# A change to a kernel

A Trainium2 kernel in Tile. Each change is traced through the code before it is run; then its result is given, and at the end why.

## The inputs

From the reference program:

~~~python
D_MODEL = 1024
BATCH = 1
SEQ = 256
DEPTH = 4
CHUNK = 64
Q_BLOCK = 128
N_MIXERS = 3
MLA_HEADS = 16
QK_NOPE = 64
QK_ROPE = 32
V_HEAD = 64
Q_LORA = 384
KV_LORA = 256
ROPE_THETA = 10000.0
CONV_WIDTH = 31
POOL_WINDOWS = (2, 4, 8, 16)
POOL_GROUPS = len(POOL_WINDOWS)
D_FF = 4 * D_MODEL
NORM_EPS = 1e-6
NEG_INF = -1e30
kernel_name = "hybrid_mla_conformer_pool_trunk"
_first_inputs = setup_inputs
_narrow_inputs = setup_inputs
~~~

The reference program's inputs, by name, type and shape:

~~~text
x: float32 [1, 256, 1024]
c: float32 [1, 1024]
positions: int32 [1, 256]
ada_w: float32 [4, 1024, 6144]
ada_b: float32 [4, 6144]
norm_g: float32 [4, 4, 1024]
mla_w_dq: float32 [2, 1024, 384]
mla_q_norm_g: float32 [2, 384]
mla_w_uq: float32 [2, 384, 1536]
mla_w_dkv: float32 [2, 1024, 288]
mla_kv_norm_g: float32 [2, 256]
mla_w_ukv: float32 [2, 256, 2048]
mla_w_o: float32 [2, 1024, 1024]
conv_w_pw1: float32 [1, 1024, 2048]
conv_b_pw1: float32 [1, 2048]
conv_w_dw: float32 [1, 31, 1024]
conv_b_dw: float32 [1, 1024]
conv_ln_g: float32 [1, 1024]
conv_ln_b: float32 [1, 1024]
conv_w_pw2: float32 [1, 1024, 1024]
conv_b_pw2: float32 [1, 1024]
pool_w: float32 [1, 4, 256, 256]
pool_b: float32 [1, 4, 256]
pool_scale: float32 [1, 1024]
ffn_w1: float32 [4, 1024, 4096]
ffn_w2: float32 [4, 4096, 1024]
~~~

## The kernel

This version passes the check below.

~~~python
import math
from contextlib import ExitStack
import numpy as np
import concourse.bass as bass
import concourse.tile as tile
from concourse import mybir
from concourse.masks import make_identity
from concourse._compat import with_exitstack
F32 = mybir.dt.float32
F32R = mybir.dt.float32r
I32 = mybir.dt.int32
BF16 = mybir.dt.bfloat16
AF = mybir.ActivationFunctionType
ALU = mybir.AluOpType
AX = mybir.AxisListType
PSUM = bass.MemoryType.PSUM
P = 128
D = 1024
S = 256
NT = S // P
KT = D // P
DEPTH = 4
HEADS = 16
NOPE = 64
ROPE = 32
VH = 64
QL = 384
KVL = 256
QKD = NOPE + ROPE
CHUNK = 64
CW = 31
EPS = 1e-6
NEG = -1e30
HG = 4
NG = HEADS // HG
NFC = 16
SCALE = 1.0 / math.sqrt(QKD)
NRAW = 5
NADA = 4
NHL = 6
GFREE = 2
CF = 15
@with_exitstack
def tile_trunk(ctx: ExitStack, tc: tile.TileContext, x, cT, pos, invf, ada_w, ada_bg,
               w_dkv, w_dq, q_g, kv_g, w_ukv, w_uq, w_o,
               w_pw1, b_pw1, w_dw, b_dw, ln_g, ln_b, w_pw2, b_pw2,
               pool_w, pool_b, pool_s, pool_band, w1, w2, out, nsub=2 * DEPTH):
    nc = tc.nc
    V = nc.vector
    A = nc.scalar
    G = nc.gpsimd
    T = nc.tensor
    cp = ctx.enter_context(tc.tile_pool(name="cp", bufs=1))
    raws = ctx.enter_context(tc.tile_pool(name="raws", bufs=NRAW))
    araws = ctx.enter_context(tc.tile_pool(name="araws", bufs=NADA))
    his = ctx.enter_context(tc.tile_pool(name="his", bufs=NHL))
    los = ctx.enter_context(tc.tile_pool(name="los", bufs=NHL))
    act = ctx.enter_context(tc.tile_pool(name="act", bufs=1))
    tmp = ctx.enter_context(tc.tile_pool(name="tmp", bufs=2))
    sm = ctx.enter_context(tc.tile_pool(name="sm", bufs=4))
    ps = ctx.enter_context(tc.tile_pool(name="ps", bufs=1, space=PSUM))
    dr = ctx.enter_context(tc.tile_pool(name="dr", bufs=3, space=bass.MemoryType.DRAM))
    def bank(tag, name):
        return ps.tile([P, 512], F32, tag=tag, name=name, bufs={"y": 4, "h": 3, "ada": 1}[tag])
    ctx.enter_context(tc.manual_schedule(engines={mybir.EngineType.SP}))
    ct_in = cp.tile([P, KT], F32, name="ct_in")
    nc.sync.dma_start(ct_in, cT)
    xs = cp.tile([P, NT, D], F32, name="xs")
    pos_sb = cp.tile([P, NT], I32, name="pos_sb")
    bg = cp.tile([P, 2, 512], F32, name="bg")
    G.memset(bg, 0.0)
    ident = cp.tile([P, P], F32, name="ident")
    make_identity(nc, ident)
    mhalf = cp.tile([P, 1], F32, name="mhalf")
    G.memset(mhalf, -0.5)
    ones_c = cp.tile([P, 32], F32, name="ones_c")
    G.memset(ones_c, 1.0)
    ones_f = cp.tile([33, P], F32, name="ones_f")
    G.memset(ones_f, 1.0)
    ones_r = cp.tile([1, P], F32R, name="ones_r")
    V.tensor_copy(ones_r, ones_f[0:1])
    c_act = cp.tile([P, KT, 32], F32, name="c_act")
    A.activation(c_act, ct_in.unsqueeze(2).to_broadcast([P, KT, 32]), AF.Silu)
    def rsqrt_eps(*ms):
        v = sm.tile([P, 1], F32, tag="v", name="v")
        if len(ms) == 3:
            e = sm.tile([P, 1], F32, tag="v", name="e")
            G.tensor_scalar(e, ms[0], ms[1], None, ALU.add)
            ms = (e, ms[2])
        if len(ms) == 1:
            G.tensor_scalar(v, ms[0], EPS, None, ALU.add)
        else:
            G.tensor_scalar(v, ms[0], ms[1], EPS, ALU.add, ALU.add)
        r = sm.tile([P, 1], F32, tag="r", name="r")
        gate["pow"] = G.tensor_tensor(r, v, mhalf, op=ALU.pow)
        return r
    def sq(src, n, acc):
        junk = tmp.tile([P, 512], BF16, tag="junk", name="junk", bufs=1)
        A.activation(junk[:, :src.shape[-1]], src, AF.Square, scale=1.0 / math.sqrt(n),
                     accum_out=acc)
    gate = {"act": None, "dve": None, "pool": None, "pe": None, "free": 0}
    def nosync(ins, behind):
        tc.add_manual_dep(ins.ins, behind.ins.name,
                          mybir.DependencyInfo(mybir.DependencyClass.NoSync,
                                               mybir.DependencyReason.DATA),
                          reason="after the chain")
    def after(ins, eng):
        if gate[eng] is not None and -12 < gate["free"] <= 0:
            nosync(ins, gate[eng])
    fetched = {}
    def fetch(src):
        raw = raws.tile([P, D], F32, tag="raw", name="raw")[0:src.shape[0], 0:src.shape[1]]
        nc.sync.dma_start(raw, src)
        fetched[(src.tensor.name, src.offset)] = raw
    def load(src, pre=None):
        o = (slice(0, src.shape[0]), slice(0, src.shape[1]))
        key = (src.tensor.name, src.offset)
        if key not in fetched:
            fetch(src)
        raw = fetched.pop(key)
        if pre is not None:
            pre(raw)
        h = his.tile([P, D], F32R, tag="hi", name="hi")[o]
        l = los.tile([P, D], F32R, tag="lo", name="lo")[o]
        after(A.copy(h, raw), "act")
        after(V.tensor_tensor(l, raw, h.bitcast(F32), op=ALU.subtract), "dve")
        gate["free"] -= 1
        return h, l
    rows = {}
    todo = [(i, g, k) for i in range(DEPTH) for g in (0, 2, 1) for k in range(KT)][KT:]
    nfetched = [0]
    units = []
    scope = [None]
    grp = {}
    def ada_fetch(n):
        for _ in range(n):
            if nfetched[0] == len(todo):
                return
            i, g, k = todo[nfetched[0]]
            nfetched[0] += 1
            raw = araws.tile([P, 2048], F32, tag="araw", name="araw")
            nc.sync.dma_start(raw, ada_w[i, g, k])
            units.append((i, g, k, raw))
            if k == 5:
                nc.sync.dma_start(bg[0:P:32], ada_bg[i, g])
    def ada(n, vec=False):
        for _ in range(n):
            if not units:
                ada_fetch(1)
            if not units:
                return
            i, g, k, raw = units.pop(0)
            if k == 0:
                grp.clear()
            if vec:
                ck = c_act[:, k, 0:1]
                first = "acc" not in grp
                if first:
                    grp["acc"] = scope[0].tile([P, 2048], F32, tag="acc", name="acc", bufs=1)
                acc = grp["acc"]
                for h in range(2):
                    sl = slice(D * h, D * h + D)
                    if first:
                        V.tensor_scalar(acc[:, sl], raw[:, sl], ck, None, ALU.mult)
                    else:
                        V.scalar_tensor_tensor(acc[:, sl], raw[:, sl], ck, acc[:, sl],
                                               op0=ALU.mult, op1=ALU.add)
            else:
                ada_mm(c_act[:, k, :], raw, k == KT - 1 and "acc" not in grp)
            if k == KT - 1:
                if "acc" in grp:
                    ada_mm(ones_c, grp["acc"], True)
                row = act.tile([P, 512], F32, tag=f"row{g}", name=f"row{g}",
                               bufs=2 if g == 1 else 1)
                V.tensor_tensor(row, grp["pt"], bg[:, 0], op=ALU.add)
                if g == 1:
                    V.tensor_tensor(row, row, bg[:, 1], op=ALU.mult)
                else:
                    V.scalar_tensor_tensor(row[64:], row[64:], 1.0, bg[64:, 1],
                                           op0=ALU.add, op1=ALU.mult)
                rows[(i, g)] = row
    def ada_mm(lhsT, raw, stop):
        first = "pt" not in grp
        if first:
            grp["pt"] = bank("ada", "adap")
        for j in range(4):
            mm = T.matmul(grp["pt"][32 * j:32 * j + 32, :], lhsT, raw[:, 512 * j:512 * j + 512],
                          start=first, stop=stop)
            if gate["pe"] is not None:
                nosync(mm, gate["pe"])
    def first_fetch(h):
        raw = []
        for q in range(4):
            raw.append(araws.tile([P, 2048], F32, tag="araw", name="araw"))
            nc.sync.dma_start(raw[q], ada_w[0, 0, 4 * h + q])
        return raw
    def first_sums(h, raw):
        pt = bank("ada" if h == 0 else "h", "adaf")
        for q in range(4):
            for kk in range(2):
                for j in range(2):
                    c0 = 1024 * kk + 512 * j
                    p0 = 64 * j + 32 * h
                    T.matmul(pt[p0:p0 + 32, :], c_act[:, 2 * q + kk, :], raw[q][:, c0:c0 + 512],
                             start=(q == 0 and kk == 0), stop=(q == 3 and kk == 1))
        return pt
    def first_rows(h, pt):
        row = rows[(0, 0)]
        s = slice(64 + 32 * h, 96 + 32 * h)
        V.tensor_tensor(row[s], pt[s], bg[s, 0], op=ALU.add)
        a = V.scalar_tensor_tensor(row[s], row[s], 1.0, bg[s, 1], op0=ALU.add, op1=ALU.mult)
        G.partition_broadcast(bct["a"][:, 512 * h:512 * h + 512], row[s.start:s.start + 1, :],
                              channels=P)
        s = slice(32 * h, 32 * h + 32)
        nosync(V.tensor_tensor(row[s], pt[s], bg[s, 0], op=ALU.add), a)
    bct = {}
    def bcast(tag, row, j):
        t = act.tile([P, D], F32, tag=f"bc_{tag}", name=f"bc_{tag}")
        for h in range(2):
            p0 = 32 * (2 * j + h)
            ins = G.partition_broadcast(t[:, 512 * h:512 * h + 512], row[p0:p0 + 1, :], channels=P)
            if tag == "g" and gate["pool"] is not None:
                nosync(ins, gate["pool"])
        bct[tag] = t
    def prep(row):
        bcast("a", row, 1)
        bct["sh"] = row
    def pieces(t):
        return [slice(0, 512), slice(512, 1024)] if t == 0 else \
            [slice(0, 512), slice(512, 768), slice(768, 1024)]
    def cols(ms):
        return [ms[:, n:n + 1] for n in range(ms.shape[-1])]
    def scaled(t):
        xa = tmp.tile([P, D], F32, tag="xa", name="xa")
        pcs = pieces(t)
        ms = sm.tile([P, 3], F32, tag="ms", name="ms")[:, 0:len(pcs)]
        for n, sl in enumerate(pcs):
            sq(xs[:, t, sl], D, ms[:, n:n + 1])
        for h in range(2):
            sl = slice(512 * h, 512 * h + 512)
            V.tensor_tensor(xa[:, sl], xs[:, t, sl], bct["a"][:, sl], op=ALU.mult)
        return xa, ms
    def shifts(h, tag):
        b = bank(tag, "hT_ps")
        for k in range(4):
            T.matmul(b[:, k * P:(k + 1) * P], bct["sh"][32 * h:32 * h + 1, k * P:(k + 1) * P],
                     ones_f[32 * h:32 * h + 1, :], start=(k == 0), stop=False,
                     skip_group_check=True)
        return b
    def prenorm_tok(t, xa, ms):
        r = rsqrt_eps(*cols(ms))
        dg = tmp.tile([P, P], F32, tag="dg", name="dg")
        A.activation(dg, ident, AF.Copy, scale=r)
        bs = []
        for h in range(2):
            b = shifts(h, "y" if t and h else "h")
            for k in range(4):
                kk = 4 * h + k
                mm = T.matmul(b[:, k * P:(k + 1) * P], xa[:, kk * P:(kk + 1) * P], dg,
                              start=False, stop=True, skip_group_check=True)
                if t:
                    gate["pe"] = mm
            bs.append(b.rearrange("p (k t) -> p k t", k=4))
        return bs
    def split_sink():
        hi = act.tile([P, KT, S], F32R, tag="hT_hi", name="hT_hi")
        lo = act.tile([P, KT, S], F32R, tag="hT_lo", name="hT_lo")
        def fill(t, h, b):
            for k0, nk in ((0, 2), (2, 2)) if t and not h else ((0, 4),):
                o = (slice(None), slice(4 * h + k0, 4 * h + k0 + nk), slice(t * P, (t + 1) * P))
                bk = b[:, k0:k0 + nk]
                gate["act"] = A.copy(hi[o], bk)
                gate["dve"] = V.tensor_tensor(lo[o], bk, hi[o].bitcast(F32), op=ALU.subtract)
            gate["free"] = GFREE
        class Sink:
            prepare = staticmethod(scaled)
            bs = {}
            def chain(self, t, xa, ms):
                self.bs[t] = prenorm_tok(t, xa, ms)
            def finish(self, t):
                for h, b in enumerate(self.bs.pop(t)):
                    fill(t, h, b)
        Sink.fill = staticmethod(fill)
        return Sink(), hi, lo
    def start(sink):
        rows[(0, 0)] = bct["sh"] = act.tile([P, 512], F32, tag="row0", name="row0")
        bct["a"] = act.tile([P, D], F32, tag="bc_a", name="bc_a")
        xas, dgs = [], []
        def sums(t):
            ms = sm.tile([P, 3], F32, tag="ms", name="ms")[:, 0:2]
            for n in range(2):
                sq(xs[:, t, 512 * n:512 * n + 512], D, ms[:, n:n + 1])
            r = rsqrt_eps(*cols(ms))
            dg = tmp.tile([P, P], F32, tag="dg", name="dg")
            A.activation(dg, ident, AF.Copy, scale=r)
            dgs.append(dg)
            xas.append(tmp.tile([P, D], F32, tag="xa", name="xa"))
        def channels(h, pt):
            first_rows(h, pt)
            sl = slice(512 * h, 512 * h + 512)
            for t in range(NT):
                xa = V.tensor_tensor(xas[t][:, sl], xs[:, t, sl], bct["a"][:, sl], op=ALU.mult)
            for t in range(NT):
                b = shifts(h, "h")
                for k in range(4):
                    kk = 4 * h + k
                    gate["pe"] = T.matmul(b[:, k * P:(k + 1) * P], xas[t][:, kk * P:(kk + 1) * P],
                                          dgs[t], start=False, stop=True, skip_group_check=True)
                sink.fill(t, h, b.rearrange("p (k t) -> p k t", k=4))
            return xa
        def down_weights(a, b):
            for src, w in ((w_dkv, KVL + ROPE), (w_dq, QL)):
                for k in range(a, b, 2):
                    fetch(src[0].rearrange("p k n -> p (k n)")[:, w * k:w * (k + 2)])
        nc.sync.dma_start(xs[:, 0], x[0])
        nc.sync.dma_start(bg[0:P:32], ada_bg[0, 0])
        rope_tables()
        sums(0)
        raw = first_fetch(0)
        nc.sync.dma_start(xs[:, 1], x[1])
        down_weights(0, 4)
        sums(1)
        pt = first_sums(0, raw)
        raw = first_fetch(1)
        down_weights(4, 8)
        xa = channels(0, pt)
        channels(1, first_sums(1, raw))
        gate.update(act=None, dve=xa, free=0)
    def small_loads():
        nc.sync.dma_start(qgs, q_g.rearrange("j p k -> p j k"))
        nc.sync.dma_start(kgs, kv_g.rearrange("j p k -> p j k"))
        for nm, src in (("b1", b_pw1), ("bd", b_dw), ("lg", ln_g), ("lb", ln_b)):
            nc.sync.dma_start(vecs[nm], src[0])
        nc.sync.dma_start(wd, w_dw[0])
    def postnorm(t, ys, last=False):
        pcs = pieces(t)
        ms = sm.tile([P, 3], F32, tag="ms", name="msy")[:, 0:len(pcs)]
        vs = []
        for n, sl in enumerate(pcs):
            h = sl.start // 512
            hs = slice(sl.start - 512 * h, sl.stop - 512 * h)
            if hs.start == 0:
                v = tmp.tile([P, 512], F32, tag="v", name="v", bufs=3)
            sq(ys[h][:, hs], D, ms[:, n:n + 1])
            V.tensor_tensor(v[:, hs], ys[h][:, hs], bct["g"][:, sl], op=ALU.mult)
            vs.append(v[:, hs])
        r = rsqrt_eps(*cols(ms))
        for sl, v in zip(pcs, vs):
            V.scalar_tensor_tensor(xs[:, t, sl], v, r, xs[:, t, sl], op0=ALU.mult, op1=ALU.add)
            if last:
                nc.sync.dma_start(out[t, :, sl], xs[:, t, sl])
    def boundary(ys, sink, units):
        ada(units)
        for t in range(NT):
            if ys is not None:
                postnorm(t, ys[t], last=sink is None)
            if sink is not None:
                p = sink.prepare(t)
                if t == 1:
                    sink.finish(0)
                sink.chain(t, *p)
        if sink is not None:
            sink.finish(1)
            gate["pool"] = gate["pow"]
    def mm3(o, ah, al, bh, bl, start, stop):
        T.matmul(o, ah, bh, start=start, stop=False, skip_group_check=True)
        T.matmul(o, ah, bl, start=False, stop=False, skip_group_check=True)
        return T.matmul(o, al, bh, start=False, stop=stop, skip_group_check=True)
    def colblock(src, hh, hl, name):
        parts = [load(src[p]) for p in range(2)]
        b = bank("h", name)
        for p, (wh, wl) in enumerate(parts):
            for k in range(4):
                kk = 4 * p + k
                for f in range(2):
                    s = slice(k * 256 + f * P, k * 256 + f * P + P)
                    mm3(b[:, 256 * f:256 * f + 256], wh[:, s], wl[:, s], hh[:, kk], hl[:, kk],
                        start=(kk == 0 and f == 0), stop=(kk == KT - 1))
        return b
    def rowblock(srcs, lh, ll, y, first, last):
        parts = [load(s_) for s_ in srcs]
        ks = range(len(parts))
        if last:
            order = [(k, t, ns) for t in range(NT) for ns in pieces(t) for k in ks]
        else:
            order = [(k, t, ns) for k in ks for t in range(NT) for ns in pieces(0)]
        for k, t, ns in order:
            wh, wl = parts[k]
            ts = slice(t * P, (t + 1) * P)
            n = ns.start // 512
            mm = mm3(y[t][n][:, ns.start - 512 * n:ns.stop - 512 * n], lh[k][:, ts], ll[k][:, ts],
                     wh[:, ns], wl[:, ns], start=(first and k == 0), stop=(last and k == ks[-1]))
            if last:
                gate["pe"] = mm
    def y_banks():
        return [[bank("y", f"y{t}{n}") for n in range(2)] for t in range(NT)]
    def ffn(i, h, units, ahead, mid):
        hh, hl = h
        bcast("g", rows[(i, 1)], 1)
        y = None
        with tc.tile_pool(name=f"ffn{i}", bufs=3) as fp:
            scope[0] = fp
            pend = []
            for c in range(NFC):
                hb = colblock(w1[i, c], hh, hl, "h1")
                r = fp.tile([P, 512], F32, tag="r", name="r", bufs=2)
                A.activation(r, hb, AF.Relu)
                gh = fp.tile([P, 512], F32R, tag="gh", name="gh")
                A.activation(gh, r, AF.Square)
                V.tensor_tensor(r, r, r, op=ALU.mult)
                gl = fp.tile([P, 512], F32R, tag="gl", name="gl")
                gli = V.tensor_tensor(gl, r, gh.bitcast(F32), op=ALU.subtract)
                with tc.issue_after(gli.ins):
                    ada(units[c], vec=True)
                if c == CF:
                    ada_fetch(ahead)
                if c == 12:
                    mid()
                pend.append((c, gh, gl))
                if len(pend) == 2 and c < NFC - 1:
                    if y is None:
                        y = y_banks()
                    cc, gh, gl = pend.pop(0)
                    rowblock([w2[i, 2 * cc + k] for k in range(2)], halves(gh), halves(gl), y,
                             cc == 0, False)
            rowblock([w2[i, 2 * cc + k] for cc in (NFC - 2, NFC - 1) for k in range(2)],
                     halves(pend[0][1]) + halves(pend[1][1]),
                     halves(pend[0][2]) + halves(pend[1][2]), y, False, True)
        return y
    def halves(g):
        return [g[:, 0:S], g[:, S:]]
    cs = cp.tile([P, NT, 2, 16], F32, name="cs")
    sn = cp.tile([P, NT, 2, 16], F32, name="sn")
    def rope_tables():
        nc.sync.dma_start(pos_sb, pos)
        fr = cp.tile([P, 16], F32, name="fr")
        nc.sync.dma_start(fr, invf.to_broadcast([P, 16]))
        pf = sm.tile([P, NT], F32, tag="pf", name="pf")
        V.tensor_copy(pf, pos_sb)
        ang = sm.tile([P, NT, 16], F32, tag="ang", name="ang")
        for t in range(NT):
            V.tensor_scalar(ang[:, t], fr, pf[:, t:t + 1], None, ALU.mult)
        magic = 1.5 * 2.0 ** 23
        kq = sm.tile([P, NT, 16], F32, tag="kq", name="kq")
        for mult in (2.0 ** 12, 1.0):
            full = 2.0 * math.pi * mult
            V.tensor_scalar(kq, ang, 1.0 / full, magic, ALU.mult, ALU.add)
            V.tensor_scalar(kq, kq, magic, None, ALU.subtract)
            rest = full
            for s in range(5):
                if s < 4:
                    q = 2.0 ** (math.floor(math.log2(rest)) - 6)
                    part = math.floor(rest / q) * q
                else:
                    part = rest
                rest -= part
                V.scalar_tensor_tensor(ang, kq, -part, ang, op0=ALU.mult, op1=ALU.add)
        lim = 3.1415925
        V.tensor_scalar(ang, ang, lim, -lim, ALU.min, ALU.max)
        A.activation(sn[:, :, 0], ang, AF.Sin)
        V.tensor_scalar(sn[:, :, 1], sn[:, :, 0], -1.0, None, ALU.mult)
        V.scalar_tensor_tensor(ang, ang, -1.0, ang, op0=ALU.mult, op1=ALU.max)
        V.tensor_scalar(ang, ang, -1.0, math.pi / 2, ALU.mult, ALU.add)
        A.activation(cs[:, :, 0], ang, AF.Sin)
        V.tensor_copy(cs[:, :, 1], cs[:, :, 0])
    def rope(t, src, dst, nh):
        def bc(tab):
            return tab[:, t].unsqueeze(1).to_broadcast([P, nh, 2, 16])
        X = src.rearrange("p h (a f) -> p h a f", a=2)
        a = sm.tile([P, nh, 2, 16], F32, tag=f"ra{nh}", name="ra", bufs=2)
        b = sm.tile([P, nh, 2, 16], F32, tag=f"rb{nh}", name="rb", bufs=2)
        V.tensor_tensor(a, X, bc(cs), op=ALU.mult)
        V.tensor_tensor(b, X, bc(sn), op=ALU.mult)
        V.tensor_tensor(dst[:, :, 0:16], a[:, :, 0], b[:, :, 1], op=ALU.add)
        V.tensor_tensor(dst[:, :, 16:32], a[:, :, 1], b[:, :, 0], op=ALU.add)
    def mla(i, h, units, ahead):
        j = i // 3
        hh, hl = h
        with tc.tile_pool(name=f"mla{i}", bufs=1) as mp:
            qg, kg = qgs[:, j], kgs[:, j]
            qf = [mp.tile([P, NT, HG, QKD + 2], F32, name=f"qf{k}") for k in range(1)]
            kf = [mp.tile([P, NT, HG, QKD + 2], F32, name=f"kf{k}") for k in range(1)]
            for k in range(1):
                G.memset(qf[k][:, :, :, QKD:], 0.0)
                G.memset(kf[k][:, :, :, QKD:], 0.0)
                for t in range(NT):
                    G.memset(qf[k][0:CHUNK, t, :, QKD + t:QKD + t + 1], NEG)
                    G.memset(kf[k][CHUNK:, t, :, QKD + t:QKD + t + 1], 1.0)
            kr = mp.tile([P, NT, 1, ROPE], F32, name="kr")
            def down(src, width, rank, gains, nm):
                hi = mp.tile([P, rank // P, S], F32R, name=f"{nm}_hi")
                lo = mp.tile([P, rank // P, S], F32R, name=f"{nm}_lo")
                bs = [bank("y", f"{nm}{t}") for t in range(NT)]
                for kk in range(KT):
                    if kk % 2 == 0:
                        wh, wl = load(src[:, width * kk:width * (kk + 2)])
                    ws = slice((kk % 2) * width, (kk % 2 + 1) * width)
                    for t in range(NT):
                        ts = slice(t * P, (t + 1) * P)
                        mm3(bs[t][:, :width], hh[:, kk, ts], hl[:, kk, ts],
                            wh[:, ws], wl[:, ws], start=(kk == 0), stop=(kk == KT - 1))
                    if kk == 3:
                        yield None
                for t in range(NT):
                    ms = sm.tile([P, 3], F32, tag="ms", name="msc")
                    sq(bs[t][:, :rank], rank, ms[:, 0:1])
                    r = rsqrt_eps(ms[:, 0:1])
                    cn = tmp.tile([P, D], F32, tag="xa", name="cn")
                    V.tensor_scalar(cn[:, :rank], bs[t][:, :rank], r, None, ALU.mult)
                    if width > rank:
                        rope(t, bs[t][:, rank:width].unsqueeze(1), kr[:, t], 1)
                    b = bank("h", f"{nm}T")
                    for k in range(rank // P):
                        T.transpose(b[:, k * P:(k + 1) * P], cn[:, k * P:(k + 1) * P], ident)
                    for k in range(rank // P):
                        o = (slice(None), k, slice(t * P, (t + 1) * P))
                        bk = b[:, k * P:(k + 1) * P]
                        A.activation(hi[o], bk, AF.Copy, scale=gains[:, k:k + 1])
                        V.scalar_tensor_tensor(lo[o], bk, gains[:, k:k + 1], hi[o].bitcast(F32),
                                               op0=ALU.mult, op1=ALU.subtract)
                yield hi, lo
            dkv = down(w_dkv[j].rearrange("p k n -> p (k n)"), KVL + ROPE, KVL, kg, "ck")
            dq = down(w_dq[j].rearrange("p k n -> p (k n)"), QL, QL, qg, "cq")
            next(dkv)
            next(dq)
            ckh, ckl = next(dkv)
            cqh, cql = next(dq)
            def up_weights(g):
                for src in (w_ukv[j, g], w_uq[j, g][:, :2 * QL], w_uq[j, g][:, 2 * QL:]):
                    fetch(src)
            up_weights(0)
            ada(units[0])
            oh = act.tile([P, KT, S], F32R, tag="hT_hi", name="o_hi")
            ol = act.tile([P, KT, S], F32R, tag="hT_lo", name="o_lo")
            def project(g):
                q_, k_ = qf[0], kf[0]
                if g == 1:
                    ada(units[1])
                v_ = mp.tile([P, NT, HG, VH], F32, tag="v", name="v_sb", bufs=2)
                wh, wl = load(w_ukv[j, g])
                for t in range(NT):
                    b = bank("h", "kv_ps")
                    ts = slice(t * P, (t + 1) * P)
                    for k in range(2):
                        ws = slice(512 * k, 512 * k + 512)
                        mm3(b, ckh[:, k, ts], ckl[:, k, ts], wh[:, ws], wl[:, ws],
                            start=(k == 0), stop=(k == 1))
                    bb = b.rearrange("p (h d) -> p h d", h=HG)
                    A.copy(k_[:, t, :, 0:NOPE], bb[:, :, 0:NOPE])
                    V.tensor_copy(v_[:, t], bb[:, :, NOPE:])
                    G.tensor_copy(k_[:, t, :, NOPE:QKD], kr[:, t].to_broadcast([P, HG, ROPE]))
                wq = [load(w_uq[j, g][:, :2 * QL]), load(w_uq[j, g][:, 2 * QL:])]
                if g + 1 < NG:
                    up_weights(g + 1)
                for t in range(NT):
                    b = bank("h", "q_ps")
                    ts = slice(t * P, (t + 1) * P)
                    for k in range(3):
                        wh, wl = wq[k // 2]
                        ws = slice(QL * (k % 2), QL * (k % 2) + QL)
                        mm3(b[:, :QL], cqh[:, k, ts], cql[:, k, ts], wh[:, ws], wl[:, ws],
                            start=(k == 0), stop=(k == 2))
                    bb = b[:, :QL].rearrange("p (h d) -> p h d", h=HG)
                    A.copy(q_[:, t, :, 0:NOPE], bb[:, :, 0:NOPE])
                    rope(t, bb[:, :, NOPE:], q_[:, t, :, NOPE:QKD], HG)
                kT = mp.tile([P, HG, S], F32, tag="kT", name="kT", bufs=1)
                qT = mp.tile([P, HG, S], F32, tag="qT", name="qT", bufs=1)
                n = QKD + 2
                for s_, d_, cpy in ((k_, kT, A.copy), (q_, qT, V.tensor_copy)):
                    for h2 in range(2):
                        b = bank("h", "qkT_ps")
                        for e in range(2):
                            for t in range(NT):
                                c0 = e * S + t * P
                                T.transpose(b[0:n, c0:c0 + P], s_[:, t, 2 * h2 + e, :], ident)
                        cpy(d_[0:n, 2 * h2:2 * h2 + 2, :],
                            b[0:n, :].rearrange("p (e t) -> p e t", e=2))
                return kT, qT, v_
            def scores(g, kT, qT, v_, tag="y"):
                n = QKD + 2
                p0 = mp.tile([P, HG, P], F32, tag="p0", name="p0")
                p1 = mp.tile([P, HG, S], F32, tag="p1", name="p1")
                mx = sm.tile([P, NT, HG], F32, tag="mx", name="mx")
                nm = sm.tile([P, NT, HG], F32, tag="nm", name="nm")
                su = sm.tile([P, NT, HG], F32, tag="su", name="su")
                rc = sm.tile([P, NT, HG], F32, tag="rc", name="rc")
                for t, hs in ((0, (0, 1, 2, 3)), (1, (0, 1)), (1, (2, 3))):
                    b = bank(tag, "s_ps")
                    w = P * (t + 1)
                    pr = p0 if t == 0 else p1
                    for e, h in enumerate(hs):
                        T.matmul(b[:, e * w:(e + 1) * w], qT[0:n, h, t * P:(t + 1) * P],
                                 kT[0:n, h, 0:w], start=(e == 0), stop=True,
                                 skip_group_check=True)
                    hsl = slice(hs[0], hs[-1] + 1)
                    V.tensor_reduce(mx[:, t, hsl], b.rearrange("p (e k) -> p e k", k=w),
                                    axis=AX.X, op=ALU.max)
                    V.tensor_scalar(nm[:, t, hsl], mx[:, t, hsl], -SCALE, None, ALU.mult)
                    for e, h in enumerate(hs):
                        A.activation(pr[:, h, :], b[:, e * w:(e + 1) * w], AF.Exp, scale=SCALE,
                                     bias=nm[:, t, h:h + 1], accum_out=su[:, t, h:h + 1])
                    V.reciprocal(rc[:, t, hsl], su[:, t, hsl])
                    for h in hs:
                        V.tensor_scalar(pr[:, h, :], pr[:, h, :], rc[:, t, h:h + 1], None, ALU.mult)
                return g, p0, p1, v_
            def values(g, p0, p1, v_, tag="y"):
                ptA = mp.tile([P, HG, S], F32, tag="ptA", name="ptA")
                ptB = mp.tile([P, HG, P], F32, tag="p0", name="ptB")
                for src, c0, dst, cpy in ((p0, 0, ptA[:, :, 0:P], A.copy),
                                          (p1, 0, ptA[:, :, P:], V.tensor_copy),
                                          (p1, P, ptB, A.copy)):
                    b = bank(tag, "pT_ps")
                    for h in range(HG):
                        T.transpose(b[:, h * P:(h + 1) * P], src[:, h, c0:c0 + P], ident)
                    cpy(dst, b.rearrange("p (h t) -> p h t", h=HG))
                b = bank(tag, "o_ps")
                for pr in range(2):
                    for e in range(2):
                        h = 2 * pr + e
                        T.matmul(b[64 * e:64 * e + 64, pr * S:pr * S + S], v_[:, 0, h, :],
                                 ptA[:, h, :], start=(pr == 0), stop=False, skip_group_check=True)
                    for e in range(2):
                        h = 2 * pr + e
                        T.matmul(b[64 * e:64 * e + 64, pr * S + P:pr * S + S], v_[:, 1, h, :],
                                 ptB[:, h, :], start=False, stop=True, skip_group_check=True)
                o = (slice(None), slice(2 * g, 2 * g + 2), slice(None))
                bb = b.rearrange("p (a t) -> p a t", a=2)
                A.copy(oh[o], bb)
                V.tensor_tensor(ol[o], bb, oh[o].bitcast(F32), op=ALU.subtract)
            def out_rows(g):
                rowblock([w_o[j, 2 * g + k] for k in range(2)],
                         [oh[:, 2 * g + k] for k in range(2)],
                         [ol[:, 2 * g + k] for k in range(2)], y, g == 0, False)
            cur = project(0)
            for g in range(NG - 1):
                sc = scores(g, *cur)
                cur = project(g + 1)
                values(*sc)
                ada(units[2 + g])
            y = y_banks()
            sc = scores(NG - 1, *cur, tag="h")
            values(*sc, tag="h")
            ada(units[5])
            if (i, 2) in rows:
                prep(rows[(i, 2)])
            bcast("g", rows[(i, 1)], 0)
            out_rows(0)
            out_rows(1)
            ada_fetch(ahead)
            rowblock([w_o[j, 4 + k] for k in range(4)], [oh[:, 4 + k] for k in range(4)],
                     [ol[:, 4 + k] for k in range(4)], y, False, True)
        return y
    def conv(i, h, units, ahead):
        j = i // 3
        hh, hl = h
        with tc.tile_pool(name=f"conv{i}", bufs=1) as vp:
            scope[0] = vp
            i32 = vp.tile([P, 32], F32, name="i32")
            V.tensor_tensor(i32, ident[:, 0:32], ident[:, 32:64], op=ALU.add)
            V.tensor_tensor(i32, i32, ident[:, 64:96], op=ALU.add)
            V.tensor_tensor(i32, i32, ident[:, 96:128], op=ALU.add)
            up = [vp.tile([P, 288], F32, name=f"up{k}") for k in range(3)]
            for k in range(3):
                G.memset(up[k][:, 0:30], 0.0)
                G.memset(up[k][:, 286:288], 0.0)
            ctok = [[bank("y", f"ctok{t}{n}") for n in range(2)] for t in range(NT)]
            def taps(m, u4, dg, c0, w):
                b = bank("h", "dw_ps")
                for mm in range(8):
                    for q in range(4):
                        T.matmul(b[32 * q:32 * q + 32, 0:w], dg[:, mm, q, :],
                                 u4[:, q, mm + c0:mm + c0 + w], start=(mm == 0), stop=(mm == 7))
                uc = vp.tile([P, S], F32, tag="uc", name="uc", bufs=2)
                A.activation(uc[:, 0:w], b[:, 0:w], AF.Identity, bias=vecs["bd"][:, m:m + 1])
                for t in range(w // P):
                    T.transpose(ctok[c0 // P + t][m // 4][:, (m % 4) * P:(m % 4) * P + P],
                                uc[:, t * P:(t + 1) * P], ident)
            def diags(m):
                dg = vp.tile([P, 8, 4, 32], F32, tag="dg", name="dg", bufs=2)
                V.tensor_tensor(dg, wd[:, m].rearrange("p (a b) -> p a b", a=8).unsqueeze(3)
                                .to_broadcast([P, 8, 4, 32]),
                                i32.unsqueeze(1).unsqueeze(1).to_broadcast([P, 8, 4, 32]),
                                op=ALU.mult)
                return dg
            def spread_taps(m, ud):
                u4 = vp.tile([P, 4, 264], F32, tag="u4", name="u4", bufs=3)
                for jj in range(4):
                    nc.sync.dma_start(u4[32 * jj:32 * jj + 32],
                                      ud[:, :, 8 * jj:8 * jj + 264].rearrange("b r t -> r b t"))
                return m, u4
            pend, dgs, uds = [], [], []
            for m in range(2):
                for p in range(2):
                    fetch(w_pw1[j, m, p])
            for m in range(KT):
                if m + 2 < KT:
                    for p in range(2):
                        fetch(w_pw1[j, m + 2, p])
                hb = colblock(w_pw1[j, m], hh, hl, "pw1")
                sg = vp.tile([P, S], F32, tag="sg", name="sg", bufs=2)
                A.activation(sg, hb[:, S:], AF.Sigmoid, bias=vecs["b1"][:, 8 + m:9 + m])
                u = up[m % 3]
                V.scalar_tensor_tensor(u[:, 30:286], hb[:, :S], vecs["b1"][:, m:m + 1], sg,
                                       op0=ALU.add, op1=ALU.mult)
                ud = dr.tile([4, 32, 288], F32, tag="ud", name="ud")
                nc.sync.dma_start(ud.rearrange("b r t -> (b r) t"), u)
                uds.append((m, ud))
                if m > 0:
                    pend.append(spread_taps(*uds.pop(0)))
                if m > 0:
                    dgs.append(diags(m - 1))
                if len(pend) == 2:
                    taps(*pend.pop(0), dgs.pop(0), 0, S)
                ada(units[m], vec=True)
            pend.append(spread_taps(*uds.pop(0)))
            dgs.append(diags(KT - 1))
            for t in range(NT):
                for p, dg in zip(pend, dgs):
                    taps(*p, dg, t * P, P)
            prep(rows[(i, 2)])
            bcast("g", rows[(i, 1)], 0)
            sh_ = act.tile([P, KT, S], F32R, tag="hT_hi", name="s_hi")
            sl_ = act.tile([P, KT, S], F32R, tag="hT_lo", name="s_lo")
            un = []
            for t in range(NT):
                st = sm.tile([P, 2, 6], F32, tag="st", name="st")
                for n in range(2):
                    V.bn_stats(st[:, n], ctok[t][n])
                mv = sm.tile([P, 2], F32, tag="mv", name="mv")
                V.bn_aggr(mv, st)
                r = rsqrt_eps(mv[:, 1:2])
                xn = tmp.tile([P, D], F32, tag="xa", name="un")
                for n in range(2):
                    V.tensor_scalar(xn[:, 512 * n:512 * n + 512], ctok[t][n], mv[:, 0:1], r,
                                    ALU.subtract, ALU.mult)
                un.append(xn)
            ada(units[8])
            y = y_banks()
            b2h, b2l = load(b_pw2[j])
            for t in range(NT):
                for n in range(2):
                    ns = slice(512 * n, 512 * n + 512)
                    T.matmul(y[t][n], ones_r, b2h[:, ns], start=True, stop=False, skip_group_check=True)
                    T.matmul(y[t][n], ones_r, b2l[:, ns], start=False, stop=False, skip_group_check=True)
            for g in range(4):
                b = bank("h", "sT_ps")
                for k in range(2):
                    for t in range(NT):
                        kk = 2 * g + k
                        T.transpose(b[:, k * S + t * P:k * S + t * P + P],
                                    un[t][:, kk * P:(kk + 1) * P], ident)
                sv = vp.tile([P, 4, 264], F32, tag="u4", name="sv", bufs=3)
                sv = sv.rearrange("p a b -> p (a b)")[:, 0:2 * S].rearrange("p (a b) -> p a b", a=2)
                for k in range(2):
                    kk = 2 * g + k
                    A.activation(sv[:, k], b[:, k * S:(k + 1) * S], AF.Silu,
                                 scale=vecs["lg"][:, kk:kk + 1], bias=vecs["lb"][:, kk:kk + 1])
                o = (slice(None), slice(2 * g, 2 * g + 2), slice(None))
                V.tensor_copy(sh_[o], sv)
                V.tensor_tensor(sl_[o], sv, sh_[o].bitcast(F32), op=ALU.subtract)
            for g in range(2):
                rowblock([w_pw2[j, 2 * g + k] for k in range(2)],
                         [sh_[:, 2 * g + k] for k in range(2)],
                         [sl_[:, 2 * g + k] for k in range(2)], y, False, False)
            ada_fetch(ahead)
            rowblock([w_pw2[j, 4 + k] for k in range(4)], [sh_[:, 4 + k] for k in range(4)],
                     [sl_[:, 4 + k] for k in range(4)], y, False, True)
        return y
    def pool_consts(pp, j):
        psc = pp.tile([P, D], F32, name="psc")
        nc.sync.dma_start(psc, pool_s[j].to_broadcast([P, D]))
        band = pp.tile([P, 4, NT, P + 16], F32, name="band")
        nc.sync.dma_start(band, pool_band)
        shb = pp.tile([P, D], F32, name="shb")
        for h in range(2):
            G.partition_broadcast(shb[:, 512 * h:512 * h + 512],
                                  bct["sh"][32 * h:32 * h + 1, :], channels=P)
        return psc, band, shb
    def pool(i, head, consts, units, ahead):
        j = i // 3
        psc, band, shb = consts
        if True:
            def gains(raw):
                r = raw.rearrange("p (g k d) -> p g k d", g=2, k=2)
                for g in range(2):
                    sl = 512 * gains.n + 256 * g
                    V.tensor_tensor(r[:, g], r[:, g],
                                    psc[:, sl:sl + 256].unsqueeze(1).to_broadcast([P, 2, 256]),
                                    op=ALU.mult)
                gains.n += 1
            gains.n = 0
            def gain_row(raw):
                V.tensor_tensor(raw, raw, psc[0:1, :], op=ALU.mult)
            for k in range(2):
                fetch(pool_w[j, k])
            fetch(pool_b[j])
            hs = []
            class Sink:
                prepare = staticmethod(scaled)
                def chain(self, t, xa, ms):
                    r = rsqrt_eps(*cols(ms))
                    for h in range(2):
                        sl = slice(512 * h, 512 * h + 512)
                        V.scalar_tensor_tensor(xa[:, sl], xa[:, sl], r, shb[:, sl],
                                               op0=ALU.mult, op1=ALU.add)
                    hs.append(xa)
                def finish(self, t):
                    pass
            head(Sink())
            for k in range(2):
                fetch(w1[i, 0, k])
            ada(units)
            wp = [load(pool_w[j, k], gains) for k in range(2)]
            bh, bl = load(pool_b[j], gain_row)
            prep(rows[(i, 2)])
            bcast("g", rows[(i, 1)], 0)
            ph = act.tile([P, KT, S], F32R, tag="hT_hi", name="p_hi")
            pl = act.tile([P, KT, S], F32R, tag="hT_lo", name="p_lo")
            for g in range(4):
                b = bank("h", "pT_ps")
                for t, (c0, w) in enumerate(((0, P + 16), (P, P))):
                    for k in range(2):
                        kk = 2 * g + k
                        T.matmul(b[:, S * k + c0:S * k + c0 + w], hs[t][:, kk * P:(kk + 1) * P],
                                 band[:, g, t, 0:w], start=(t == 0 and k == 0), stop=(t == 1),
                                 skip_group_check=True)
                kg = slice(2 * g, 2 * g + 2)
                b = b.rearrange("p (k t) -> p k t", k=2)
                A.copy(ph[:, kg], b)
                V.tensor_tensor(pl[:, kg], b, ph[:, kg].bitcast(F32), op=ALU.subtract)
            y = y_banks()
            for t in range(NT):
                ts = slice(t * P, (t + 1) * P)
                for n in range(2):
                    ns = slice(512 * n, 512 * n + 512)
                    T.matmul(y[t][n], ones_r, bh[:, ns], start=True, stop=False, skip_group_check=True)
                    T.matmul(y[t][n], ones_r, bl[:, ns], start=False, stop=False, skip_group_check=True)
                for g in range(4):
                    for k in range(2):
                        a, b = wp[g // 2]
                        ws = slice((2 * (g % 2) + k) * 256, (2 * (g % 2) + k) * 256 + 256)
                        kk = 2 * g + k
                        mm3(y[t][g // 2][:, 256 * (g % 2):256 * (g % 2) + 256], ph[:, kk, ts],
                            pl[:, kk, ts], a[:, ws], b[:, ws], start=False, stop=(k == 1))
        return y
    MIX = {0: ([3, 3, 3, 3, 2, 2], 0, 0), 1: ([0, 1, 1, 1, 1, 0, 0, 0, 4], 4, 4),
           2: (4, 4, 0), 3: ([1, 1, 1, 1, 0, 0], 4, 0)}
    spread = [0, 2, 1, 2, 1, 1, 2, 1, 1, 2, 1, 1, 1, 0, 0, 0]
    FF = {0: (spread, 0, 4), 1: (spread, 4, 4), 2: ([0] + [1] * 8 + [0] * 7, 0, 4),
          3: ([0] * 16, 0, 0)}
    qgs = cp.tile([P, q_g.shape[0], 3], F32, name="qgs")
    kgs = cp.tile([P, kv_g.shape[0], 2], F32, name="kgs")
    vecs = {nm: cp.tile([P, w], F32, name=f"cv_{nm}")
            for nm, w in (("b1", 16), ("bd", 8), ("lg", 8), ("lb", 8))}
    wd = cp.tile([P, KT, 32], F32, name="wd")
    y = consts = None
    for s in range(nsub + 1):
        i, m = s // 2, s % 2
        sched = (FF if m else MIX).get(i)
        def head(sink):
            boundary(y, sink, sched[1])
        if s == nsub:
            boundary(y, None, 0)
        elif m == 0 and i % 3 == 2:
            y = pool(i, head, consts, sched[0], sched[2])
            pp.close()
        else:
            sink, hi, lo = split_sink()
            if s == 0:
                start(sink)
                small_loads()
            else:
                head(sink)
            if m:
                if i % 3 == 1:
                    pp = ExitStack()
                    pool_p = pp.enter_context(tc.tile_pool(name=f"pool{i + 1}", bufs=1))
                def mid():
                    if i + 1 < DEPTH:
                        prep(rows[(i + 1, 0)])
                    if i % 3 == 1:
                        nonlocal consts
                        consts = pool_consts(pool_p, (i + 1) // 3)
                y = ffn(i, (hi, lo), sched[0], sched[2], mid)
            else:
                y = (mla if i % 3 == 0 else conv)(i, (hi, lo), sched[0], sched[2])
def layout(inp):
    def f(a):
        return np.ascontiguousarray(np.asarray(a))
    n = {k: np.asarray(v) for k, v in inp.items()}
    o = {}
    o["x"] = f(n["x"].reshape(NT, P, D))
    o["cT"] = f(n["c"].reshape(KT, P).T)
    o["pos"] = f(n["positions"].reshape(NT, P).T)
    o["invf"] = (np.float32(10000.0) ** (-np.arange(0, ROPE, 2, dtype=np.float32)
                                         / np.float32(ROPE))).astype(np.float32).reshape(1, 16)
    order = [0, 1, 2, 5, 3, 4]
    o["ada_w"] = f(n["ada_w"].reshape(DEPTH, KT, P, 6, D)[:, :, :, order]
                   .reshape(DEPTH, KT, P, 3, 2 * D).transpose(0, 3, 1, 2, 4))
    first = n["ada_w"][0].reshape(4, 2, P, 6, 2, 512)[:, :, :, [0, 1]]
    o["ada_w"][0, 0] = first.transpose(4, 0, 2, 1, 3, 5).reshape(KT, P, 2 * D)
    b = n["ada_b"].reshape(DEPTH, 6, D)[:, order].reshape(DEPTH, 3, 4, 512)
    g = n["norm_g"].reshape(DEPTH, 4, 2, 512)
    bgv = np.zeros((DEPTH, 3, 4, 2, 512), np.float32)
    bgv[:, :, :, 0] = b
    bgv[:, 0, 2:, 1] = g[:, 0]
    bgv[:, 1, :2, 1] = g[:, 1]
    bgv[:, 1, 2:, 1] = g[:, 3]
    bgv[:, 2, 2:, 1] = g[:, 2]
    o["ada_bg"] = bgv
    nm = n["mla_w_dq"].shape[0]
    o["w_dkv"] = f(n["mla_w_dkv"].reshape(nm, KT, P, KVL + ROPE).transpose(0, 2, 1, 3))
    o["w_dq"] = f(n["mla_w_dq"].reshape(nm, KT, P, QL).transpose(0, 2, 1, 3))
    o["q_g"] = f(n["mla_q_norm_g"].reshape(nm, 3, P).transpose(0, 2, 1))
    o["kv_g"] = f(n["mla_kv_norm_g"].reshape(nm, 2, P).transpose(0, 2, 1))
    o["w_ukv"] = f(n["mla_w_ukv"].reshape(nm, 2, P, NG, 512).transpose(0, 3, 2, 1, 4)
                   .reshape(nm, NG, P, 1024))
    o["w_uq"] = f(n["mla_w_uq"].reshape(nm, 3, P, NG, QL).transpose(0, 3, 2, 1, 4)
                  .reshape(nm, NG, P, 1152))
    o["w_o"] = f(n["mla_w_o"].reshape(nm, KT, P, D))
    ncv = n["conv_w_pw1"].shape[0]
    o["w_pw1"] = f(n["conv_w_pw1"].reshape(ncv, 2, 4, P, 2, KT, P).transpose(0, 5, 1, 3, 2, 4, 6)
                   .reshape(ncv, KT, 2, P, D))
    o["b_pw1"] = f(n["conv_b_pw1"].reshape(ncv, 16, P).transpose(0, 2, 1))
    wdw = np.zeros((ncv, 32, D), np.float32)
    wdw[:, :CW] = n["conv_w_dw"]
    o["w_dw"] = f(wdw.reshape(ncv, 4, 8, KT, 4, 32).transpose(0, 1, 5, 3, 2, 4)
                  .reshape(ncv, P, KT, 32))
    o["b_dw"] = f(n["conv_b_dw"].reshape(ncv, KT, P).transpose(0, 2, 1))
    o["ln_g"] = f(n["conv_ln_g"].reshape(ncv, KT, P).transpose(0, 2, 1))
    o["ln_b"] = f(n["conv_ln_b"].reshape(ncv, KT, P).transpose(0, 2, 1))
    o["w_pw2"] = f(n["conv_w_pw2"].reshape(ncv, KT, P, D))
    o["b_pw2"] = f(n["conv_b_pw2"].reshape(ncv, 1, D))
    npl = n["pool_w"].shape[0]
    o["pool_w"] = f(n["pool_w"].reshape(npl, 2, 2, 2, P, 256).transpose(0, 1, 4, 2, 3, 5)
                    .reshape(npl, 2, P, D))
    o["pool_b"] = f(n["pool_b"].reshape(npl, 1, D))
    o["pool_s"] = f(n["pool_scale"].reshape(npl, 1, D))
    band = np.zeros((4, S, S), np.float32)
    for g in range(4):
        for t in range(S):
            n_ = min(t + 1, 2 << g)
            band[g, t - n_ + 1:t + 1, t] = np.float32(1.0) / np.float32(n_)
            band[g, t, t] -= np.float32(1.0)
    o["pool_band"] = np.zeros((P, 4, NT, P + 16), np.float32)
    o["pool_band"][:, :, 0] = band[:, :P, :P + 16].transpose(1, 0, 2)
    o["pool_band"][:, :, 1, :P] = band[:, P:, P:].transpose(1, 0, 2)
    o["w1"] = f(n["ffn_w1"].reshape(DEPTH, 2, 4, P, NFC, 256).transpose(0, 4, 1, 3, 2, 5)
                .reshape(DEPTH, NFC, 2, P, D))
    o["w2"] = f(n["ffn_w2"].reshape(DEPTH, 4 * KT, P, D))
    return o
_OUT = (NT, P, D)
def kernel(**inputs):
    import concourse.bacc as _bacc
    import concourse.tile as _tile
    from concourse import mybir as _mybir
    from concourse.bass_utils import run_bass_kernel_spmd as _run
    nc = _bacc.Bacc("TRN2", target_bir_lowering=False, num_devices=1)
    arrays, args = {}, []
    for name, a in layout(inputs).items():
        arrays[f"in_{name}_dram"] = a
        args.append(nc.dram_tensor(f"in_{name}_dram", a.shape, _mybir.dt.from_np(a.dtype),
                                   kind="ExternalInput").ap())
    args.append(nc.dram_tensor("out_0_dram", _OUT, _mybir.dt.from_np(np.dtype("float32")),
                               kind="ExternalOutput").ap())
    with _tile.TileContext(nc, schedule_with_timeline_sim=True) as tc:
        tile_trunk(tc, *args)
    r = _run(nc, [arrays], core_ids=[0])
    return r.results[0]["out_0_dram"].reshape(1, S, D)
~~~

## The check

Each version is built for the chip and then run in the instruction-level simulator with its race detector on. The run must end, and the outputs must be finite and agree with the reference within bounds. A version can fail by a data race, a semaphore race, a deadlock, NaN or inf, wrong values, a read of memory that it has not written, or a refusal by the build. The simulator fills memory that was never written with NaN and refuses most reads of bytes that still belong to an earlier tile. Tile gives a tile its slot at its first write; tiles of one tag take their slots in the order in which the code first writes them, while other ready work may be reordered; a deadlock over slots is found when the kernel is built.

## Change 1, to the kernel above

~~~diff
--- before.py
+++ after.py
@@ -77,6 +77,12 @@
     G.memset(ones_c, 1.0)
     ones_f = cp.tile([33, P], F32, name="ones_f")
     G.memset(ones_f, 1.0)
+    pick = cp.tile([40, 8], F32R, name="pick")
+    V.tensor_copy(pick, ident[0:40, 64:72])
+    V.tensor_copy(pick[0:8], ident[0:8, 0:8])
+    V.tensor_copy(pick[32:40], ident[32:40, 32:40])
+    sh_cols = cp.tile([P, 40], F32, name="sh_cols")
+    G.memset(sh_cols, 0.0)
     ones_r = cp.tile([1, P], F32R, name="ones_r")
     V.tensor_copy(ones_r, ones_f[0:1])
     c_act = cp.tile([P, KT, 32], F32, name="c_act")
@@ -225,6 +231,21 @@
     def prep(row):
         bcast("a", row, 1)
         bct["sh"] = row
+    def shift_rows():
+        row = bct["sh"]
+        b = bank("h", "sh_ps")
+        for k in range(4):
+            T.matmul(b[:, 2 * k:2 * k + 2], row[:, k * P:(k + 1) * P], ident[:, 0:33:32],
+                     start=(k == 0), stop=(k == 3), skip_group_check=True)
+        for a in (0, 32):
+            A.copy(sh_cols[:, a:a + 8].rearrange("p (j k) -> p j k", j=2),
+                   b[:, 0:8].rearrange("p (k j) -> p j k", j=2))
+        b2 = bank("h", "shT_ps")
+        T.transpose(b2[0:40, 0:P], sh_cols, ident)
+        st = act.tile([40, P], F32R, tag="shT", name="shT")
+        A.copy(st, b2[0:40, 0:P])
+        V.tensor_tensor(st[32:40], b2[32:40, 0:P], st[32:40].bitcast(F32), op=ALU.subtract)
+        bct["shT"] = st
     def pieces(t):
         return [slice(0, 512), slice(512, 1024)] if t == 0 else \
             [slice(0, 512), slice(512, 768), slice(768, 1024)]
@@ -242,6 +263,10 @@
         return xa, ms
     def shifts(h, tag):
         b = bank(tag, "hT_ps")
+        if "shT" in bct:
+            T.matmul(b, bct["shT"], pick[:, 4 * h:4 * h + 4].unsqueeze(2).to_broadcast([40, 4, P]),
+                     start=True, stop=False, skip_group_check=True)
+            return b
         for k in range(4):
             T.matmul(b[:, k * P:(k + 1) * P], bct["sh"][32 * h:32 * h + 1, k * P:(k + 1) * P],
                      ones_f[32 * h:32 * h + 1, :], start=(k == 0), stop=False,
@@ -435,13 +460,13 @@
         nc.sync.dma_start(pos_sb, pos)
         fr = cp.tile([P, 16], F32, name="fr")
         nc.sync.dma_start(fr, invf.to_broadcast([P, 16]))
-        pf = sm.tile([P, NT], F32, tag="pf", name="pf")
+        pf = sm.tile([P, NT], F32, tag="pf", name="pf", bufs=1)
         V.tensor_copy(pf, pos_sb)
-        ang = sm.tile([P, NT, 16], F32, tag="ang", name="ang")
+        ang = sm.tile([P, NT, 16], F32, tag="ang", name="ang", bufs=1)
         for t in range(NT):
             V.tensor_scalar(ang[:, t], fr, pf[:, t:t + 1], None, ALU.mult)
         magic = 1.5 * 2.0 ** 23
-        kq = sm.tile([P, NT, 16], F32, tag="kq", name="kq")
+        kq = sm.tile([P, NT, 16], F32, tag="kq", name="kq", bufs=1)
         for mult in (2.0 ** 12, 1.0):
             full = 2.0 * math.pi * mult
             V.tensor_scalar(kq, ang, 1.0 / full, magic, ALU.mult, ALU.add)
@@ -643,6 +668,7 @@
             ada(units[5])
             if (i, 2) in rows:
                 prep(rows[(i, 2)])
+                shift_rows()
             bcast("g", rows[(i, 1)], 0)
             out_rows(0)
             out_rows(1)
@@ -718,6 +744,7 @@
                 for p, dg in zip(pend, dgs):
                     taps(*p, dg, t * P, P)
             prep(rows[(i, 2)])
+            shift_rows()
             bcast("g", rows[(i, 1)], 0)
             sh_ = act.tile([P, KT, S], F32R, tag="hT_hi", name="s_hi")
             sl_ = act.tile([P, KT, S], F32R, tag="hT_lo", name="s_lo")
@@ -813,6 +840,7 @@
             wp = [load(pool_w[j, k], gains) for k in range(2)]
             bh, bl = load(pool_b[j], gain_row)
             prep(rows[(i, 2)])
+            shift_rows()
             bcast("g", rows[(i, 1)], 0)
             ph = act.tile([P, KT, S], F32R, tag="hT_hi", name="p_hi")
             pl = act.tile([P, KT, S], F32R, tag="hT_lo", name="p_lo")
@@ -878,6 +906,8 @@
                 def mid():
                     if i + 1 < DEPTH:
                         prep(rows[(i + 1, 0)])
+                        if (i + 1) % 3 != 2:
+                            shift_rows()
                     if i % 3 == 1:
                         nonlocal consts
                         consts = pool_consts(pool_p, (i + 1) // 3)
~~~

### Trace

1. The diff, hunk by hunk.
- Hunk 1: adds `pick` [40, 8] F32R and `sh_cols` [128, 40] F32 in `cp`; three VectorE copies from `ident`, one GpSimd memset.
- Hunk 2: adds `shift_rows`: two banks of tag "h" (`sh_ps`, `shT_ps`), four matmuls, three ScalarE copies, one transpose, one subtract, tile `st` of tag "shT" in `act` (one slot).
- Hunk 3: `shifts` uses one matmul of `bct["shT"]` against `pick` once "shT" exists.
- Hunk 4: `pf`, `ang`, `kq` get `bufs=1`.
- Hunks 5 to 7: `shift_rows()` after `prep(rows[(i, 2)])` in `mla`, `conv`, `pool`.
- Hunk 8: `shift_rows()` in `mid` unless the next layer is the pool layer.

2. `pick`. `ident[0:40, 64:72]` is all zero, so all 40 rows are written. Then `pick[j, j] = 1` and `pick[32+j, j] = 1` for j = 0..7. Each copy has one input, and input and output start on the same partition, 0 or 32. Rows 8..31 stay zero.

3. The four matmuls. `row[:, k*P:(k+1)*P]` is stationary, [128, 128]; `ident[:, 0:33:32]` has columns 0 and 32. So `b[m, 2k+j]` is the sum over all 128 partitions p of `row[p, kP+m] * ident[p, 32j]`, which is `row[32j, kP+m]`. The old code read only partition `32*h`. Are all 128 partitions written and finite, since NaN times zero is NaN? `V.tensor_tensor(row, grp["pt"], bg[:, 0], op=ALU.add)` writes the whole tile; `ada_mm` writes `grp["pt"]` in four quadrants from a 32-column `lhsT`; `G.memset(bg, 0.0)` covers the partitions that the DMA skips. `rows[(0, 0)]` from `start` never reaches `shift_rows`. No NaN enters.

4. Written-bits in `sh_ps`. Only k = 0 has `start`. The Trainium skill, "PSUM — Partial Sum Buffer", states that such a matmul clears the bits of the whole bank on the quadrants written, and that a later one overwrites where the bit is clear. k = 1, 2, 3 land on columns 2:4, 4:6, 6:8, disjoint and clear, so each overwrites.

5. Index mapping. The source view gives `b[p, 2k+j]` at (j, k); the destination gives column `a + 4j + k`. So `sh_cols[p, a+4j+k]` is the shift of channel `512j + 128k + p`. Columns 8..31 keep the memset zero. The transpose puts this in `b2[a+4j+k, p]`, rows 0..39 all written. `A.copy(st, b2[0:40, 0:P])` makes the high part in rows 0..7 and 32..39; the subtract replaces rows 32..39 by the remainder. Its PSUM input, SBUF input and output all start at partition 32, and only one input is in PSUM.

6. The new matmul in `shifts`. Output `b[m, kP+t]` is the sum over q of `st[q, m] * pick[q, 4h+k]`, which is `st[4h+k, m] + st[32+4h+k, m]`: high plus low of channel `512h + 128k + m`. For h = 1, k = 3 that is rows 7 and 39, channel 896 + m, equal to the old `bct["sh"][32, 384+m]`. Both operands are F32R, in SBUF, start at partition 0, with 40 partitions; the output is 512 columns, one bank. `start=True` overwrites all columns and sets all bits, so the following `start=False` matmuls of `xa` add. The moving operand has step 0 in its last dimension; the Trainium skill does not say whether TensorE accepts that, and the same holds for the step of 32 in step 3. Both steps stay inside one partition's row.

7. Is `bct["shT"]` ever stale? The key is never removed, so each `prep` whose row feeds `shifts` needs a `shift_rows`.
- s = 0: no key, old path.
- `mla(0)`: `todo` after the cut is (0,2), (0,1), (1,0), …; units 3+3+3+3+2+2 = 16 finish both groups, so `(0, 2) in rows` holds and s = 1 is fresh.
- `mid` of `ffn(0)`: `spread[0:13]` sums to 16, (1,0) is done at c = 6; 1 % 3 is 1, so s = 2 is fresh.
- `conv(1)` refreshes for s = 3.
- `mid` of `ffn(1)` skips; the pool sink uses `shb` from `bct["sh"]` and never calls `shifts`.
- `pool(2)` refreshes for s = 5, `mid` of `ffn(2)` for s = 6.
- `mla(3)`: units after start are 16, 16, 4+8, 4+16, 4+4, 8, which is 72; (3,2) spans 72..79, and `mla(3)` runs only 4. So `(3, 2) in rows` is false at that line.

8. Step 7 leaves s = 7 open, so the count is resolved. In `mla(3)` neither `prep` nor `shift_rows` runs. `boundary` for s = 7 calls `ada(4)` with `FF[3][1]`. That value is `FF[3] = ([0] * 16, 0, 0)`, zero, while `MIX[3][1]` is 4: the head of s = 6 runs 4 units. Step 7 omitted them. Recount: 72 after `ffn(2)`, since FF[1][1] = 4 and MIX[1][1] = 4, MIX[2][1] = 4 are in the sums and FF[2][1] is 0; then 4 at the head of s = 6 gives 76, and 4 in `mla(3)` gives 80. (3,2) is complete before the test, so `prep` and `shift_rows` do run. But (3,1) spans 80..87 and `rows[(3, 1)]` is needed next.

9. That second gap is resolved against `todo`: 96 − 8 = 88 units. `spread` is 0+2+1+2+1+1+2+1+1+2+1+1+1 = 16, and `conv` units are 4+4 = 8. Running totals: 16, 32 (`ffn(0)`), 36, 44 (`conv`), 48, 64 (`ffn(1)`), 68, 72 (`pool`), 80 (`ffn(2)`), 84, 88. The figure 72 was the total before `ffn(2)`. So (3,2), spanning 72..79, ends in `ffn(2)`, and (3,0), spanning 64..71, ends in `pool`. s = 7 is fresh.

10. Slots. Tag "h" has three slots. In `mid` at c = 12 only `hb` of that trip is live, read by the Relu written earlier; `sh_ps` and `shT_ps` are freed by copies and a subtract that depend on nothing later. In `mla` the "h" banks of `values` are read before; in `conv` the `dw_ps` banks are read by `uc`; in `pool` none is held. The single "shT" slot is rewritten after the previous boundary's matmuls, all earlier in program order. `sh_cols` is one tile, and Tile orders the rewrite behind the earlier transpose. No cycle forms. The ScalarE copy and VectorE subtract on `b2` are ordered through `st`.

11. Hunk 4. `rope_tables` runs once and makes each tile once, so one slot suffices. It frees 3 × (32 + 128 + 128) = 864 bytes; the additions are 32 + 160 + 512 = 704 bytes. Space shrinks.

12. Forecast. No certain fault was found. The riskiest new access is the broadcast F32R moving operand in `shifts`; its values are fixed by the full write `V.tensor_copy(pick, ident[0:40, 64:72])` and by the two copies after it, leaving only its acceptance at build uncertain. The version should pass.

Verdict before the run: it passes the check (chance of passing: 77 in 100).

### Result

The version passed the check.

## Why change 1 passed

A near version failed with a data race:

~~~text
PsumBankConflict: PSUM bank conflict (core 0): PE WRITE(sh_ps_1347) and the earlier PE WRITE(sh_ps_1347) both use PSUM bank 1, partitions 0-31, and nothing orders them: the earlier instruction is PE instruction #560 and engine PE is only synchronized with PE instructions through #541. PSUM collision: two Tensor Engine matmuls from different row tiles (stationary operands at SBUF partitions 0 and 32, tiling mode 32x128) write the same PSUM bank quadrant (partitions 0-127 and 0-127) without ordering. The PE array runs different row tiles of one tiling mode concurrently; on trn2 this is NRT error 1004 (PSUM_COLLISION) at 4 or more fp32 columns per matmul and silently wrong sums at 1-2 columns.
[cut]
~~~

From that version to this one:

~~~diff
--- before.py
+++ after.py
@@ -235,11 +235,10 @@
         row = bct["sh"]
         b = bank("h", "sh_ps")
-        for k in range(KT):
-            p0 = 32 * (k // 4)
-            T.matmul(b[:, k:k + 1], row[p0:p0 + 1, (k % 4) * P:(k % 4 + 1) * P],
-                     ones_f[p0:p0 + 1, 0:1], start=(k == 0), stop=(k == KT - 1),
-                     skip_group_check=True)
-        A.copy(sh_cols.rearrange("p (a k) -> p a k", k=8)[:, 0:5:4],
-               b[:, 0:8].unsqueeze(1).to_broadcast([P, 2, 8]))
+        for k in range(4):
+            T.matmul(b[:, 2 * k:2 * k + 2], row[:, k * P:(k + 1) * P], ident[:, 0:33:32],
+                     start=(k == 0), stop=(k == 3), skip_group_check=True)
+        for a in (0, 32):
+            A.copy(sh_cols[:, a:a + 8].rearrange("p (j k) -> p j k", j=2),
+                   b[:, 0:8].rearrange("p (k j) -> p j k", j=2))
         b2 = bank("h", "shT_ps")
         T.transpose(b2[0:40, 0:P], sh_cols, ident)
~~~

The riskiest place is the four matmuls of `shift_rows`, which gather partitions 0 and 32 of `row` into one bank, `sh_ps`.

The rule comes from the Trainium skill, "PSUM — Partial Sum Buffer", and the message agrees with it. TensorE writes from different row tiles of one tiling mode into one bank and quadrant collide. The result is error 1004 at 4 or more fp32 columns, and silently wrong sums at 1 or 2.

The near version used `row[p0:p0 + 1, ...]` with `p0 = 32 * (k // 4)`. Trips k = 0..3 ran on the row tile at partition 0 and k = 4..7 on the tile at partition 32, all writing `b[:, k:k + 1]`. The message names these start partitions but not the trips, so the pair is one matmul from each half; which two is not shown. With one column each, the chip would risk silently wrong sums (not run).

This version keeps it right with `T.matmul(b[:, 2 * k:2 * k + 2], row[:, k * P:(k + 1) * P], ident[:, 0:33:32], ...)`. Both operands span all 128 partitions from 0, so there is one row tile, and `ident` selects the two partitions.

The old path in `shifts` also reads `bct["sh"][32 * h:32 * h + 1, ...]`. It is protected because each `h` takes its own `bank(tag, "hT_ps")`.

The trace in hindsight. Step 3 came nearest, recording the [128, 128] stationary operand. No step tested row tiles sharing `sh_ps`.

Step 7: "which is 72" is false; 16+16+12+20+8+8 = 80. "`(3, 2) in rows` is false" is false; (3,2) spans units 72..79 and ends in `ffn(2)`.

Step 8: "72 after `ffn(2)`" is false; the total is 80. So "gives 76" should be 84 and "gives 80" should be 88. Step 9 corrected these totals. Also in step 8, "neither `prep` nor `shift_rows` runs" is false, as the end of that step says, and `boundary` for s = 7 calls `ada(0)`, not `ada(4)`.

Step 6 left two doubts open: the step-0 moving operand and the step of 32. The build and the simulator accept both; their behaviour on the chip is not run.

To carry over. When a change packs several matmuls into one PSUM bank, list the start partition and partition count of each stationary operand. Short operands starting at different 32-partition row tiles, in one tiling mode and writing one bank and quadrant, need an order between them (such as a wait or an explicit drain), separate banks or quadrants, or one common row tile, such as a full 128-partition contraction with a selector.
